# A change to a kernel

A Trainium2 kernel in raw Bass. Each change is traced through the code before it is run; then its result is given, and at the end why.

## The inputs

From the reference program:

~~~python
D_MODEL = 1024
BATCH = 1
SEQ = 1024
DEPTH = 2
GRID_W = 64
CTX_LEN = 256
CHUNK = 64
LN_EPS = 1e-5
GLA_WIDTH = D_MODEL // 2
GLA_HEADS = 4
GLA_DV = GLA_WIDTH // GLA_HEADS
GLA_DK = GLA_DV // 2
GLA_GATE_RANK = 16
GLA_GATE_NORM = 16.0
GLA_SIZES = (GLA_HEADS * GLA_DK, GLA_HEADS * GLA_DK, GLA_WIDTH, GLA_WIDTH, GLA_GATE_RANK, GLA_GATE_RANK)
GLA_COLS = sum(GLA_SIZES)
RWKV_WIDTH = D_MODEL // 2
RWKV_HEAD_DIM = 64
RWKV_HEADS = RWKV_WIDTH // RWKV_HEAD_DIM
RWKV_DECAY_RANK = 64
RWKV_ICLR_RANK = 64
RWKV_DECAY_SCALE = 0.6065306597
RWKV_GN_EPS = 64e-5
RWKV_SIZES = (RWKV_WIDTH, RWKV_WIDTH, RWKV_WIDTH, RWKV_WIDTH, RWKV_DECAY_RANK, RWKV_DECAY_RANK, RWKV_ICLR_RANK, RWKV_ICLR_RANK)
RWKV_COLS = sum(RWKV_SIZES)
EVEN_IN = GLA_COLS + RWKV_COLS
EVEN_OUT = GLA_WIDTH + RWKV_WIDTH
MLSTM_INNER = 2 * D_MODEL
MLSTM_HEADS = 4
MLSTM_DH = MLSTM_INNER // MLSTM_HEADS
QKV_BLOCK = 4
CONV_K = 3
kernel_name = 'hybrid_gla_rwkv7_mlstm_prefix_flow_block'
~~~

The reference program's inputs, by name, type and shape:

~~~text
x: float32 [1, 1024, 1024]
c: float32 [1, 1024]
ctx: float32 [1, 256, 1024]
c_ctx: float32 [1024]
mod_w: float32 [2, 1024, 3072]
mod_b: float32 [2, 3072]
ln_g: float32 [2, 1024]
ln_b: float32 [2, 1024]
e_w_in: float32 [1, 1024, 3872]
e_w_out: float32 [1, 1024, 1024]
gla_wa2_f: float32 [1, 16, 256]
gla_ba_f: float32 [1, 256]
gla_wa2_b: float32 [1, 16, 256]
gla_ba_b: float32 [1, 256]
gla_norm_g: float32 [1, 128]
rwkv_mu: float32 [1, 2304]
rwkv_w0_f: float32 [1, 512]
rwkv_ww2_f: float32 [1, 64, 512]
rwkv_w0_b: float32 [1, 512]
rwkv_ww2_b: float32 [1, 64, 512]
rwkv_a0_f: float32 [1, 512]
rwkv_wa2_f: float32 [1, 64, 512]
rwkv_a0_b: float32 [1, 512]
rwkv_wa2_b: float32 [1, 64, 512]
rwkv_k_k: float32 [1, 512]
rwkv_k_a: float32 [1, 512]
rwkv_r_k: float32 [1, 512]
rwkv_gn_g: float32 [1, 512]
rwkv_gn_b: float32 [1, 512]
o_w_in: float32 [1, 1024, 4096]
o_w_out: float32 [1, 2048, 1024]
ml_conv_w: float32 [1, 3, 3, 1, 2048]
ml_conv_b: float32 [1, 2048]
ml_wq: float32 [1, 512, 4, 4]
ml_wk: float32 [1, 512, 4, 4]
ml_wv: float32 [1, 512, 4, 4]
ml_wi_f: float32 [1, 6144, 4]
ml_bi_f: float32 [1, 4]
ml_wf_f: float32 [1, 6144, 4]
ml_bf_f: float32 [1, 4]
ml_wi_b: float32 [1, 6144, 4]
ml_bi_b: float32 [1, 4]
ml_wf_b: float32 [1, 6144, 4]
ml_bf_b: float32 [1, 4]
ml_norm_g: float32 [1, 2048]
ml_skip: float32 [1, 2048]
~~~

## The kernel

This version passes the check below. Parts that the changes do not touch are left out, as marked.

~~~python
from contextlib import ExitStack, contextmanager
import numpy as np
import concourse.bass as bass
from concourse import mybir
F32 = mybir.dt.float32
F32R = mybir.dt.float32r
I32 = mybir.dt.int32
ALU = mybir.AluOpType
ACT = mybir.ActivationFunctionType
P = 128
D = 1024
CTX = 256
SEQ = 1024
T = CTX + SEQ
KT = D // P
GRID_W = 64
ROWS = SEQ // GRID_W
CH = 128
NCH = T // CH
CTXCH = CTX // CH
# ... lines 21 to 34 left out
ORDER = [list(range(NCH)), list(range(CTXCH - 1, -1, -1)) + list(range(NCH - 1, CTXCH - 1, -1))]
# ... lines 36 to 62 left out
        n += v.shape[1]
    return at, [at["neg"][0], at["parted16"][0], at["heads"][0], at["score"][0], n]
class Names:
    pass
def fresh(G, name):
    G.count += 1
    return f"{name}_{G.count}"
@contextmanager
def phase(nc, names):
    with ExitStack() as ctx:
        handles = [ctx.enter_context(nc.semaphore(n)) for n in names.split()]
        with nc.Block() as block:
            yield block, dict(zip(names.split(), handles))
        for h in handles:
            nc.sync.sem_clear(h)
        nc.all_engine_barrier(sem_only=True)
class Steps:
    def __init__(self, eng, sem):
        self.eng, self.sem, self.n = eng, sem, 0
    def add(self, ins):
        ins.then_inc(self.sem, 1)
        self.n += 1
        return ins
    def wait(self):
        self.eng.wait_ge(self.sem, self.n)
    def publish(self, ins, sem, value):
        ins.then_inc(sem, 1)
        self.eng.wait_ge(sem, value)
    def link(self, ins):
        self.add(ins)
        self.wait()
def after(names, name):
    return names.index(name) + 1
PAIR_PARAMS = [("rwkv_mu", 0), ("rwkv_mu", 512), ("rwkv_mu", 1024), ("rwkv_mu", 1536), ("rwkv_w0_f", 0),
               ("rwkv_w0_b", 0), ("rwkv_a0_f", 0), ("rwkv_a0_b", 0), ("rwkv_k_k", 0), ("rwkv_k_a", 0),
               ("rwkv_r_k", 0), ("rwkv_gn_g", 0), ("rwkv_gn_b", 0)]
NPAIR = len(PAIR_PARAMS)
(J_MU, J_W0, J_A0, J_KK, J_KA, J_RK, J_GG, J_GB) = (0, 4, 6, 8, 9, 10, 11, 12)
V_MULR = 4 * NPAIR
V_GBA = V_MULR + 2
V_GNG = V_GBA + 4
V_C = V_GNG + 1
TILE_PARAMS = 12
GROUPS4 = 4
GCOLS = 3 * D // GROUPS4
GATE_PIECES = [(2, 512, 256, 0), (3, 0, 512, 256), (3, 512, 256, 768)]
def group_rows(g):
    return slice(32 * g, 32 * g + 32)
def mod_matmuls(pe, PS, bank, cond, modw, k):
    for off, n in ((0, 512), (512, 256)):
        for g in range(GROUPS4):
            last = pe.matmul(PS[group_rows(g), bank + off // 512, 0:n], cond[:, k, :],
                             modw[:, g * GCOLS + off:g * GCOLS + off + n], start=(k == 0), stop=(k == KT - 1))
    return last
def mod_turn(pe, G, bank, modrow):
    for i in range(GCOLS // P):
        last = pe.transpose(G.PS[:, bank + i // 4, (i % 4) * P:(i % 4 + 1) * P], modrow[:, i * P:(i + 1) * P], G.c("ident"))
    return last
def mod_columns(dve, G, bank, layer):
    src = G.PS[:, bank:bank + 2, :].rearrange("p a b -> p (a b)")[:, 0:GCOLS].rearrange("p (i g r) -> p g i r", g=GROUPS4, r=32)
    dve.tensor_copy(G.modc[:, layer, 0:12].rearrange("p (g i) w -> p g i w", g=2), src[:, 0:2, :, 0:2])
    return dve.tensor_copy(G.modc[:, layer, 12:16], src[:, 2, 0:4, 0:2])
def gate_matmul(pe, G, out, modrow, w, piece):
    g, at, n, _ = GATE_PIECES[piece]
    q = slice(32 * g, 32 * g + 2)
    return pe.matmul(out[:, 0:n], G.c("pick")[q, w * P:(w + 1) * P], modrow[q, at:at + n], start=True, stop=True)
def load_mod_bias(eng, A, modb, layer, sem):
    for g in range(GROUPS4):
        v = A.p["mod_b"][layer:layer + 1, g * GCOLS:(g + 1) * GCOLS]
        for i in range(2):
            eng.dma_start(modb[32 * g + i:32 * g + i + 1, :], v).then_inc(sem, 16)
def front_phase(nc, A, G, xnat, hi, lo, w, wlr, win):
    with ExitStack() as ctx:
        def sb(n, s):
            return ctx.enter_context(nc.sbuf_tensor(n, s, F32))
        bufs = (sb("modw", [P, 4, 2 * D]), sb("modb", [P, GCOLS]), sb("modrow", [P, GCOLS]), sb("gate", [P, 2, D]), sb("turn_out", [P, 4, 512]),
                sb("param_rows", [P, 3, P]), sb("cond_rows", [16, P]), sb("cols1", [P, 2, P]))
        front_program(nc, A, G, xnat, hi, lo, w, wlr, win, *[b[:] for b in bufs])
def front_program(nc, A, G, xnat, hi, lo, w, wlr, win, modw, modb, modrow, gates_sb, full, rows, c_rows, cols1):
    PS = G.PS
# ... lines 143 to 152 stand in the diff
        def low_part(eng, n):
            k, at, m = jobs[n]
            eng.wait_ge(s["hi_ok"], n + 1)
            eng.tensor_tensor(lo[:, k, at:at + m], full[:, n % 4, 0:m], hi[:, k, at:at + m].bitcast(F32),
                              ALU.subtract).then_inc(s["lo_pool" if n % 2 else "lo_dve"], 1)
        @block.sync
        def _(sp):
            def load(i):
                if i >= 4:
                    sp.wait_ge(s["mod_k"], i - 3)
                if i < KT:
                    sp.dma_start(ring[i % 4], A.mod_w[0, i * P:(i + 1) * P, 0:2 * D]).then_inc(ring_in[i % 4], 16)
                else:
                    k = 2 * (i - KT)
                    sp.dma_start(ring[i % 4].rearrange("p (k n) -> p k n", k=2),
                                 A.mod_w[0, k * P:(k + 2) * P, 2 * D:].rearrange("(k p) n -> p k n", p=P)).then_inc(ring_in[i % 4], 16)
# ... lines 169 to 176 stand in the diff
            sp.dma_start(wlr[:], win[:, :, GLR:GLR + 32]).then_inc(s["small_in"], 16)
            sp.wait_ge(s["cols_sb"], 3)
            for h in range(2):
                sp.dma_start(A.cols1_d[8 * h:8 * h + 8].rearrange("i p j -> p i j"),
                             cols1[:, h, 0:8 * TILE_PARAMS].rearrange("p (i j) -> p i j", i=8)).then_inc(s["stored"], 16)
            sp.dma_start(A.cols0_d.rearrange("i p j -> p i j"),
                         G.vc[:, 0:V_MULR].rearrange("p (i j) -> p i j", i=4)).then_inc(s["stored"], 16)
            for g in range(2):
                sp.wait_ge(s["gate_sb"], 3 * (g + 1))
                sp.dma_start(A.gates_d[g], gate[g]).then_inc(s["stored"], 16)
            sp.wait_ge(s["stored"], 5 * 16)
            sp.wait_ge(s["w_in"], 16)
            sp.wait_ge(s["small_in"], 16)
        @block.tensor
        def _(pe):
            def shift_scale(k):
                pe.wait_ge(ring_in[k % 4], 16 * (k // 4 + 1))
                for off, n, groups in ((0, 512, (0, 1, 2)), (512, 256, (0, 1))):
                    for g in groups:
                        last = pe.matmul(PS[group_rows(g), off // 512, 0:n], G.cond[:, k, :], ring[k % 4][:, g * GCOLS + off:g * GCOLS + off + n],
                                         start=(k == 0), stop=(k == KT - 1))
                last.then_inc(s["mod_k"], 1)
                return last
            def gates(i):
                x = KT + i
                pe.wait_ge(ring_in[x % 4], 16 * (x // 4 + 1))
                for j in range(2):
                    k = 2 * i + j
                    for g, off, n, _ in GATE_PIECES:
                        at = j * D + g * GCOLS + off - 2 * D
                        last = pe.matmul(PS[group_rows(g), 2 + off // 512, 0:n], G.cond[:, k, :], ring[x % 4][:, at:at + n],
                                         start=(k == 0), stop=(k == KT - 1))
                last.then_inc(s["mod_k"], 1)
            pe.wait_ge(s["consts"], 16)
            pe.wait_ge(s["c_in"], 32)
            pe.transpose(PS[:, 6, 0:16], c_rows, G.c("ident")[0:16, 0:16]).then_inc(s["c_ps"], 1)
            pe.wait_ge(s["cond_sb"], 1)
            for k in range(KT):
                shift_scale(k)
# ... lines 216 to 223 stand in the diff
                    last = pe.transpose(PS[:, 4 + n % 4, i * P:(i + 1) * P], xnat[:, at // P + i, k * P:(k + 1) * P], G.c("ident"))
                last.then_inc(s["turned"], 1)
                if n == COLS_AT:
                    pe.wait_ge(s["rows_in"], 16 * n_rows)
                    pe.transpose(PS[:, 0, 0:V_C], rows[0:V_C, 0, :], G.c("ident")[0:V_C, 0:V_C])
                    q = 8 * TILE_PARAMS
                    for h in range(2):
                        turned = pe.transpose(PS[:, 0, P * (h + 1):P * (h + 1) + q], rows[0:q, 1 + h, :], G.c("ident")[0:q, 0:q])
                    turned.then_inc(s["cols"], 1)
                if n in GATES_AT:
                    gates(GATES_AT[n])
                if PIECES_AT <= n < PIECES_AT + 6:
                    j = n - PIECES_AT
                    if j == 0:
                        pe.wait_ge(s["gate_row"], 2)
                        pe.wait_ge(s["cols_sb"], 3)
                    if j >= 2:
                        pe.wait_ge(s["gate_sb"], j - 1)
                    gate_matmul(pe, G, PS[:, j % 2, :], modrow, j // 3, j % 3).then_inc(s["gate_ps"], 1)
        @block.scalar
        def _(act):
            act.dma_start(c_rows[0:8, :], A.p["c"][0].rearrange("(i n) -> i n", n=P)).then_inc(s["c_in"], 16)
            act.dma_start(c_rows[8:16, :], A.p["c_ctx"].rearrange("(i n) -> i n", n=P)).then_inc(s["c_in"], 16)
            act.wait_ge(s["zeroed"], 3)
            load_mod_bias(act, A, modb, 0, s["modb_in"])
            act.wait_ge(s["c_ps"], 1)
            act.activation(G.cond[:, :, 0:2].rearrange("p k w -> p w k"), PS[:, 6, 0:16].rearrange("p (w k) -> p w k", w=2),
                           ACT.Silu).then_inc(s["cond_sb"], 1)
            for j, (name, at) in enumerate(PAIR_PARAMS):
                act.dma_start(rows[j:j + 3 * NPAIR + 1:NPAIR, 0, :],
                              A.p[name][0, at:at + 512].rearrange("(i n) -> i n", n=P)).then_inc(s["rows_in"], 16)
            act.dma_start(rows[V_MULR:V_MULR + 2, 0, :],
                          A.p["rwkv_mu"][0, 2048:2304].rearrange("(i n) -> i n", n=P)).then_inc(s["rows_in"], 16)
            for d, name in enumerate(("gla_ba_f", "gla_ba_b")):
                act.dma_start(rows[V_GBA:V_GBA + 4, 0, 64 * d:64 * d + 64],
                              A.p[name][0].rearrange("(i n) -> i n", n=64)).then_inc(s["rows_in"], 16)
            act.dma_start(rows[V_GNG:V_GNG + 1, 0, :], A.p["gla_norm_g"]).then_inc(s["rows_in"], 16)
            one = [A.p["ml_conv_w"][0, t // 3, t % 3, 0] for t in range(9)] + \
                [A.p[n][0] for n in ("ml_conv_b", "ml_norm_g", "ml_skip")]
            for j, v in enumerate(one):
                v = v.rearrange("(h i n) -> h i n", h=2, n=P)
                for h in range(2):
                    act.dma_start(rows[j:j + 7 * TILE_PARAMS + 1:TILE_PARAMS, 1 + h, :], v[h]).then_inc(s["rows_in"], 16)
            for n, (k, at, m) in enumerate(jobs):
                act.wait_ge(s["taken"], n + 1)
                act.activation(hi[:, k, at:at + m], full[:, n % 4, 0:m], ACT.Copy).then_inc(s["hi_ok"], 1)
                if PIECES_AT <= n < PIECES_AT + 6:
                    j = n - PIECES_AT
                    _, _, size, to = GATE_PIECES[j % 3]
                    act.wait_ge(s["gate_ps"], j + 1)
                    act.activation(gate[j // 3][:, to:to + size], PS[:, j % 2, 0:size], ACT.Copy).then_inc(s["gate_sb"], 1)
        @block.gpsimd
        def _(pool):
            for n in range(1, len(jobs), 2):
                low_part(pool, n)
        @block.vector
        def _(dve):
            dve.memset(modb, 0.0).then_inc(s["zeroed"], 1)
            dve.memset(G.cond[:], 0.0).then_inc(s["zeroed"], 1)
            dve.memset(modrow, 0.0).then_inc(s["zeroed"], 1)
            dve.wait_ge(s["zeroed"], 3)
            dve.wait_ge(s["modb_in"], 16 * 2 * GROUPS4)
            dve.wait_ge(s["mod_k"], KT)
            ps = PS[:, 0:2, :].rearrange("p a b -> p (a b)")
            dve.tensor_tensor(modrow[0:64], ps[0:64, 0:GCOLS], modb[0:64], ALU.add)
            dve.tensor_tensor(modrow[64:96, 0:512], ps[64:96, 0:512], modb[64:96, 0:512], ALU.add).then_inc(s["mod_row"], 1)
            dve.wait_ge(s["vec_ps"], 1)
            mod_columns(dve, G, 4, 0).then_inc(s["vec_sb"], 1)
            dve.wait_ge(s["vec_sb"], 1)
            dve.tensor_scalar(G.modc[:, 0, 8:16], G.modc[:, 0, 8:16], 1.0, None, ALU.add).then_inc(s["vec_sb"], 1)
            dve.wait_ge(s["vec_sb"], 2)
            for n, (k, at, m) in enumerate(jobs):
                which = 1 if at < CTX else 0
                dve.wait_ge(s["turned"], n + 1)
                if n >= 4:
                    dve.wait_ge(s["lo_pool" if n % 2 else "lo_dve"], n // 2 - 1)
                dve.tensor_scalar(full[:, n % 4, 0:m], PS[:, 4 + n % 4, 0:m], G.modc[:, 0, 8 + k, which:which + 1],
                                  G.modc[:, 0, k, which:which + 1], ALU.mult, ALU.add).then_inc(s["taken"], 1)
                if n % 2:
                    low_part(dve, n - 1)
                if n == COLS_AT + 2:
                    dve.wait_ge(s["cols"], 1)
                    dve.tensor_copy(G.vc[:, 0:V_C], PS[:, 0, 0:V_C]).then_inc(s["cols_sb"], 1)
                    q = 8 * TILE_PARAMS
                    for h in range(2):
                        dve.tensor_copy(cols1[:, h, 0:q], PS[:, 0, P * (h + 1):P * (h + 1) + q]).then_inc(s["cols_sb"], 1)
                if n == ROWS_AT:
                    dve.wait_ge(s["mod_k"], LOADS)
                    gs = PS[:, 2:4, :].rearrange("p a b -> p (a b)")
                    dve.tensor_tensor(modrow[64:96, 512:GCOLS], gs[64:96, 512:GCOLS], modb[64:96, 512:GCOLS], ALU.add).then_inc(s["gate_row"], 1)
                    dve.tensor_tensor(modrow[96:128], gs[96:128, 0:GCOLS], modb[96:128], ALU.add).then_inc(s["gate_row"], 1)
def modulate_split(nc, G, layer, xnat, hi, lo, full, first_loads, n_first, first_high, first_low):
    PS = G.PS
    jobs = [(k, at, w) for k in range(KT) for at, w in ((0, CTX), (CTX, 512), (CTX + 512, 512))]
    with phase(nc, "w_in small_in turned taken hi_ok lo_dve lo_pool w_hi w_lo") as (block, s):
        def low_part(eng, n):
            k, at, w = jobs[n]
# ... lines 321 to 329 left out
        def _(pe):
            for n, (k, at, w) in enumerate(jobs):
                if n >= 4:
                    pe.wait_ge(s["taken"], n - 3)
                for i in range(w // P):
                    last = pe.transpose(PS[:, n % 4, i * P:(i + 1) * P], xnat[:, at // P + i, k * P:(k + 1) * P], G.c("ident"))
                last.then_inc(s["turned"], 1)
        @block.vector
        def _(dve):
            for n, (k, at, w) in enumerate(jobs):
# ... lines 340 to 348 left out
        def _(act):
            for n, (k, at, w) in enumerate(jobs):
# ... lines 351 to 355 left out
        def _(pool):
            for n in range(1, len(jobs), 2):
# ... lines 358 to 393 left out
MIXED0 = [n for n, t in enumerate(TILES0) if t[0] in ("wl", "al", "k", "r", "v", "g")]
POSTED0 = [n for n, t in enumerate(TILES0) if t[0] in ("wl", "g")]
STORED0 = [n for n, t in enumerate(TILES0) if t[0] not in ("wl", "al")]
# ... lines 397 to 400 left out
for _p in range(4):
    _b = PREP_AT + PREP_TILES * _p
    PREP_PE[_b, 0], PREP_PE[_b, 1] = [("w0", _p)], [("a0", _p)] + ([("blk1", _p - 1)] if _p else [])
    PREP_PE[_b, 2] = [("bonus", _p - 1)] if _p else []
    PREP_PE[_b + 1, 0], PREP_PE[_b + 1, 1], PREP_PE[_b + 1, 2] = [("w1", _p)], [("a1", _p)], [("ksum", _p)]
# ... lines 406 to 413 left out
def values_phase(nc, A, G, hi, lo, free, win, w, wh, wl, wvh, wvl, wlr):
    sizes = np.cumsum([0, 2 * T, 2 * 3 * D, GCOLS, GCOLS]).tolist()
# ... lines 416 to 419 left out
    sems = ("w_in0 w_in1 first_hi first_lo hi_ok lo_pool lr_ps lg_ok m_in0 m_in1 mod_k zeroed modb_in mod_row vec_ps vec_sb gate_ps gate_sb "
            "v_ps v_sb v_out0 v_out1 small step")
    with phase(nc, sems) as (block, s):
# ... lines 423 to 426 left out
        def _(sp):
# ... lines 428 to 447 left out
            for m in range(NCH):
                if m + 2 < KT:
                    sp.wait_ge(s["mod_k"], m + 1)
# ... lines 451 to 460 left out
        def _(pe):
            def mod(k):
                pe.wait_ge(m_in[k % 2], 16 * (k // 2 + 1))
                mod_matmuls(pe, PS, 6, G.cond, modw[:, k % 2], k).then_inc(s["mod_k"], 1)
# ... lines 465 to 475 left out
            for m in range(NCH):
# ... lines 477 to 488 left out
                if m == KT:
                    pe.wait_ge(s["mod_row"], 1)
                    mod_turn(pe, G, 6, modrow).then_inc(s["vec_ps"], 1)
            for j in range(3):
                if j == 0:
                    pe.wait_ge(s["vec_sb"], 1)
# ... lines 495 to 498 left out
        def _(act):
            act.activation(wvh[:, :, 0:P], w[:, 0], ACT.Copy).then_inc(s["first_hi"], 1)
            act.wait_ge(s["zeroed"], 1)
            load_mod_bias(act, A, modb, 1, s["modb_in"])
# ... lines 503 to 527 left out
        def _(dve):
            step = Steps(dve, s["step"])
            dve.memset(modb, 0.0).then_inc(s["zeroed"], 1)
            dve.wait_ge(s["modb_in"], 16 * 2 * GROUPS4)
            dve.wait_ge(s["mod_k"], KT)
            dve.tensor_tensor(modrow, PS[:, 6:8, :].rearrange("p a b -> p (a b)")[:, 0:GCOLS], modb, ALU.add).then_inc(s["mod_row"], 1)
            dve.wait_ge(s["vec_ps"], 1)
            step.link(mod_columns(dve, G, 6, 1))
            dve.tensor_scalar(G.modc[:, 1, 8:16], G.modc[:, 1, 8:16], 1.0, None, ALU.add).then_inc(s["vec_sb"], 1)
            for j, (_, _, n, at) in enumerate(GATE_PIECES):
                dve.wait_ge(s["gate_ps"], j + 1)
                dve.tensor_copy(gate[:, at:at + n], PS[:, 6 + j % 2, 0:n]).then_inc(s["gate_sb"], 1)
def project_phase(nc, A, G, xnat, hi, lo, LW, LA):
    win = A.p["e_w_in"][0].rearrange("(k p) n -> p k n", p=P)
    with ExitStack() as ctx:
        def sb(n, s, t=F32):
            return ctx.enter_context(nc.sbuf_tensor(n, s, t))
        free = xnat[:].rearrange("p c d -> p (c d)")
        w = sb("w_in0", [P, 2, KT, P])
        wlr = sb("w_lr", [P, KT, 32])
        front_phase(nc, A, G, xnat, hi, lo, w, wlr, win)
# ... lines 549 to 551 left out
        with nc.sbuf_tensor("w_v_hi", [P, KT, 4 * P], F32R) as wvh, nc.sbuf_tensor("w_v_lo", [P, KT, 4 * P], F32R) as wvl:
# ... lines 553 to 558 left out
        PL = sb("PL", [P, 2, NCH])
        half, ka1 = sb("half", [P, 2]), sb("ka1", [P, 4])
# ... lines 561 to 581 left out
        sems = ("w_in0 w_in1 hi_ok lo_ok prod evicted mixed posted stored0 stored1 step consts lr_in k_in r_in v_in "
                "pp_ps by_act by_dve sq_ok c_ok ln_ok root e_ok pl_ok ready0 ready1 rk_ok kh_ok st0 st1 st_pl st_bonus pstep half_ok blk_st")
        with phase(nc, sems) as (block, s):
# ... lines 585 to 604 left out
            def _(sp):
# ... lines 606 to 614 left out
                def load_wab(p):
                    if p:
                        sp.wait_ge(s["pp_ps"], PREP_SEQ.index(("a1", p - 1, 2)) + 1)
                    for d in range(2):
                        for i, x in enumerate(("rwkv_ww2_", "rwkv_wa2_")):
                            sp.dma_start(wab[64 * d:64 * d + 64, i], A.p[x + "fb"[d]][0][:, p * P:(p + 1) * P]).then_inc(s["lr_in"], 16)
                def prep_io(n):
# ... lines 622 to 626 left out
                    if k == 0:
                        if p == 0:
                            load_wab(0)
                        if p:
                            sp.wait_ge(s["kh_ok"], p)
                            sp.dma_start(K, A.v0_d[p - 1]).then_inc(s["v_in"], 16)
                            for i, (at, x) in enumerate(((S_AT, sg[1]), (S_BT, kk), (S_KT, kt[1]), (S_RT, rt[1]))):
# ... lines 634 to 645 left out
                    elif k == 4:
# ... lines 647 to 650 left out
                        for i, (at, x) in enumerate(((S_BT, aa[0]), (S_RT, rt[0]), (S_AT, sg[0]), (S_KT, kt[0]))):
                            sp.wait_ge(ready[0], 4 * p + i + 1)
                            put(p, 0, at, x)
                sp.dma_start(G.cst_pair[:], A.consts[:, G.ends[2]:G.ends[3]]).then_inc(s["consts"], 16)
# ... lines 655 to 675 left out
            def _(pe):
# ... lines 677 to 708 left out
                for n in range(last + 1):
# ... lines 710 to 714 left out
                    for i in range(3):
# ... lines 716 to 718 left out
                        for name, p in PREP_PE.get((n, i), []):
                            if name == "w0":
                                pe.wait_ge(s["lr_in"], 64 * (p + 1))
                                if p == 0:
                                    pe.wait_ge(s["posted"], count(POSTED0, 0))
                                    pe.wait_ge(s["mixed"], 2)
                                    pe.wait_ge(s["consts"], 16)
# ... lines 726 to 738 left out
            def _(act):
# ... lines 740 to 758 left out
                def exponents(p):
# ... lines 760 to 762 left out
                    for d in range(2):
                        act.wait_ge(s["c_ok"], 2 * p + d + 1)
                        act.activation(kt[d], rt[d], ACT.Exp, scale=DEC, bias=half[:, 1:2])
                        ends = rt[d].rearrange("p (c t) -> p c t", t=CH)[:, :, (CH - 1) * (1 - d)]
                        act.activation(PL[:, d], ends, ACT.Exp, scale=-DEC).then_inc(s["pl_ok"], 1)
                        act.activation(sg[d], sg[d], ACT.Exp, scale=-DEC, bias=half[:, 0:1])
                        act.wait_ge(s["pl_ok"], 2 * p + d + 1)
                        act.activation(rt[d], rt[d], ACT.Exp, scale=-DEC, bias=half[:, 0:1]).then_inc(s["e_ok"], 1)
# ... lines 771 to 808 left out
            def _(dve):
# ... lines 810 to 820 left out
                dve.memset(half[:, 0:1], HALF).then_inc(s["half_ok"], 1)
                dve.memset(half[:, 1:2], -HALF).then_inc(s["half_ok"], 1)
# ... lines 823 to 923 left out
def rwkv_units(nc, A, G):
    with ExitStack() as ctx:
        def sb(n, s):
            return ctx.enter_context(nc.sbuf_tensor(n, s, F32))
# ... lines 928 to 940 left out
        PL, cols = sb("PL_all", [P, 4, 2, NCH]), sb("pair_cols_all", [P, 4, NPAIR])
# ... lines 942 to 944 left out
        sems = (loads + " consts once zero bx_ps bx_sb kx_ps kx_sb rk_sb nat_ps nat_sb z_ps z_sb rel_in inv_ok zt_ok zu_st zt_st x_in y32_ps y32_sb "
# ... lines 946 to 962 left out
        with phase(nc, sems) as (block, s):
            ld = [s[f"ld{c}"] for c in range(NCH)]
            @block.sync
            def _(sp):
# ... lines 967 to 988 left out
                def blocks_back(n):
                    def back(dst, src, k):
                        sp.dma_start(dst, src[10 * k:10 * k + 10].rearrange("b s t -> s b t")).then_inc(s["x_in"], 16)
# ... lines 992 to 1014 left out
                def gla_in():
# ... lines 1016 to 1019 left out
                    sp.dma_start(G.cst0[:], A.consts[:, G.ends[1]:G.ends[2]]).then_inc(s["gla_in"], 16)
                sp.dma_start(G.cst_rwkv[:], A.consts[:, G.ends[3]:G.ends[4]]).then_inc(s["consts"], 16)
# ... lines 1022 to 1026 left out
                sp.dma_start(cols[:], A.cols0_d.rearrange("a p j -> p a j")).then_inc(s["once"], 16)
# ... lines 1028 to 1052 left out
            def _(pe):
                def scores(m, x, bank):
                    n, c = chunk(m)
                    for d in range(2):
                        for j, y in enumerate((S_AT, S_RT)):
# ... lines 1058 to 1078 left out
                def nat(m):
# ... lines 1080 to 1082 left out
                    for i, x in enumerate((S_BT, S_BT + P, S_KT, S_KT + P)):
                        pe.transpose(PS[:, 4, i * P:(i + 1) * P], part(c, x), G.c("ident"))
                    for i, x in enumerate((S_AT, S_AT + P, S_V)):
# ... lines 1086 to 1098 left out
                def y32(n):
                    pe.wait_ge(s["x_in"], 224 * (n + 1))
# ... lines 1101 to 1248 left out
                def score_stage(n):
                    p = (n - 3) // 2 if n % 2 and n >= 3 else None
                    for j, m in enumerate(half_chunks(n)):
# ... lines 1252 to 1263 left out
                def use_stage(n):
# ... lines 1265 to 1276 left out
                    for j, m in enumerate(half_chunks(n)):
# ... lines 1278 to 1302 left out
            def _(act):
# ... lines 1304 to 1348 left out
                def score_stage(n):
                    for j, m in enumerate(half_chunks(n)):
# ... lines 1351 to 1353 left out
                def use_stage(n):
# ... lines 1355 to 1358 left out
                    for j, m in enumerate(half_chunks(n)):
# ... lines 1360 to 1406 left out
            def _(dve):
# ... lines 1408 to 1475 left out
                def final(p, i):
# ... lines 1477 to 1481 left out
                    step.link(dve.tensor_scalar(yc[:, t], yc[:, t], cols[:, p, J_GG:J_GG + 1], cols[:, p, J_GB:J_GB + 1], ALU.mult, ALU.add))
                    step.link(dve.tensor_tensor(yc[:, t], yc[:, t], bonus[:, t], ALU.add))
                    dve.tensor_tensor(yc[:, t], yc[:, t], sG[:, t], ALU.mult).then_inc(s["fin"], 1)
                def score_stage(n):
                    p = (n - 3) // 2 if n % 2 and n >= 3 else None
                    for j, m in enumerate(half_chunks(n)):
# ... lines 1488 to 1497 left out
                def use_stage(n):
# ... lines 1499 to 1507 left out
                    for j, m in enumerate(half_chunks(n)):
# ... lines 1509 to 1513 left out
                dve.wait_ge(s["consts"], 16)
# ... lines 1515 to 1533 left out
def gla_units(nc, A, G):
    with ExitStack() as ctx:
        def sb(n, s):
            return ctx.enter_context(nc.sbuf_tensor(n, s, F32))
# ... lines 1538 to 1552 left out
        sems = ("zero s_zero eps_ok lgr_ok st_in0 st_in1 nat_in gv_in0 gv_in1 x_ps x_sb gate_ok log_ok sum_ok turned qd_ex kd_ex qd_ok kd_ok base_ps base_sb "
                "kn_ps kn_sb vr_ps vr_sb dist expd x_ok scored far_sb near_sb merged blk_sb outer chain o_ps o_sb squared var_ps ln_ok root y_ok "
                "stored0 stored1 step act_step")
        def levels(h):
            return [(h * NLEV + lv, b) for lv, b in enumerate(LEVELS)]
# ... lines 1558 to 1575 left out
        with phase(nc, sems) as (block, s):
# ... lines 1577 to 1616 left out
            def _(pe):
                def gates(h):
# ... lines 1619 to 1621 left out
                    for i, (off, m) in enumerate(PIECES):
# ... lines 1623 to 1637 left out
                def turn(h):
# ... lines 1639 to 1644 left out
                    for j in range(3):
                        if j == 2:
                            pe.wait_ge(s["kn_sb"], 3 * h + 1)
                        for i, c in enumerate(chunks(j)):
                            last = pe.transpose(PS[:, prep_bank(j), i * P:(i + 1) * P], kd[:, c * CH:(c + 1) * CH], G.c("ident"))
                        last.then_inc(s["kn_ps"], 1)
                def flip(h):
# ... lines 1652 to 1655 left out
                    for j in range(3):
                        if j == 2:
                            pe.wait_ge(s["vr_sb"], 3 * h + 1)
                        for i, n in enumerate(chunks(j)):
# ... lines 1660 to 1759 left out
            def _(act):
                step = Steps(act, s["act_step"])
                def gate_in(h):
                    if h:
                        act.wait_ge(s["sum_ok"], h)
                    for i, (off, m) in enumerate(PIECES):
# ... lines 1766 to 1872 left out
            def _(pool):
                def backward(h):
# ... lines 1875 to 1882 left out
                    for j, dst in enumerate((q, k)):
                        for i, (lo, hi) in enumerate(TURNED):
# ... lines 1885 to 2025 left out
def out0_phase(nc, A, G, w_out, x_of, xnew, extra):
    with ExitStack() as ctx:
        def sb(n, s, t=F32):
            return ctx.enter_context(nc.sbuf_tensor(f"{n}0", s, t))
        w = sb("w_out", [P, 2, D])
        wh, wl = sb("w_out_hi", [P, KT, D], F32R), sb("w_out_lo", [P, KT, D], F32R)
        y = sb("y_in", [P, 4, 4 * P])
        yh, yl = sb("y_in_hi", [P, 4, 4 * P], F32R), sb("y_in_lo", [P, 4, 4 * P], F32R)
        x = sb("x_res", [P, 3, D])
        gate, ln = sb("gate_row", [P, 2, D]), sb("ln_row", [P, 2, D])
        r = sb("resid", [P, 4, D])
# ... lines 2037 to 2042 left out
        sems = ("y_in0 y_in1 y_in2 y_in3 t_in0 t_in1 w_in0 w_in1 wh_ok wl_ok yh_ok yl_ok th_ok tl_ok row_in x_in0 x_in1 x_in2 used tile_used "
                "taken summed mean_ok root added stored step eps_ok extra_in")
        FIRST = 4
        with phase(nc, sems) as (block, s):
            w_in, t_in = [s["w_in0"], s["w_in1"]], [s["t_in0"], s["t_in1"]]
            y_in, x_in = [s[f"y_in{i}"] for i in range(4)], [s["x_in0"], s["x_in1"], s["x_in2"]]
# ... lines 2049 to 2054 left out
            def _(sp):
# ... lines 2056 to 2069 left out
                def finish(n):
                    sp.wait_ge(s["added"], n + 1)
                    sp.dma_start(A.x1_d[n], xnew[:, n]).then_inc(s["stored"], 16)
                    if n + 3 < NCH:
                        sp.wait_ge(s["summed"], n + 1)
                        sp.dma_start(x[:, n % 3], x_of(n + 3)).then_inc(x_in[n % 3], 16)
                for k in range(KT):
# ... lines 2077 to 2081 left out
                    if k == 3:
                        sp.dma_start(gate[:], A.gates_d[0:2].rearrange("g p n -> p g n")).then_inc(s["row_in"], 16)
                        for i, v in enumerate(("ln_g", "ln_b")):
                            sp.dma_start(ln[:, i], A.p[v][0:1, :].broadcast_to([P, D])).then_inc(s["row_in"], 16)
                        for n in range(3):
                            sp.dma_start(x[:, n], x_of(n)).then_inc(x_in[n], 16)
# ... lines 2088 to 2127 left out
            def _(dve):
                step = Steps(dve, s["step"])
                def take(n):
# ... lines 2131 to 2133 left out
                    gt = gate[:, 1 if n < CTXCH else 0]
                    dve.tensor_tensor(r[:, n % 4], PS[:, 2 * (n % 4):2 * (n % 4) + 2, :].rearrange("p a b -> p (a b)"), gt,
                                      ALU.mult).then_inc(s["taken"], 1)
                def norm(n):
                    i, rn = n % 2, r[:, n % 4]
                    dve.wait_ge(s["taken"], n + 1)
                    dve.wait_ge(x_in[n % 3], 16 * (n // 3 + 1))
# ... lines 2141 to 2207 left out
def out_phase(nc, A, G, layer, yT_d, w_out, n_k, tiles, x_of, xnew, store, extra=None):
    with ExitStack() as ctx:
        def sb(n, s, t=F32):
            return ctx.enter_context(nc.sbuf_tensor(f"{n}{layer}", s, t))
        w = sb("w_out", [P, 2, D])
        wh, wl = sb("w_out_hi", [P, n_k, D], F32R), sb("w_out_lo", [P, n_k, D], F32R)
        y = sb("y_in", [P, YRING, 4 * P])
        yh, yl = sb("y_in_hi", [P, YRING, 4 * P], F32R), sb("y_in_lo", [P, YRING, 4 * P], F32R)
        x = sb("x_res", [P, 3, D])
        n_gate = 2 if layer == 0 else 1
        gate, ln = sb("gate_row", [P, n_gate, D]), sb("ln_row", [P, 2, D])
        r = sb("resid", [P, 4, D])
# ... lines 2220 to 2225 left out
        sems = ("y_in0 y_in1 y_in2 w_in0 w_in1 wh_ok wl_ok yh_ok yl_ok yl_late row_in x_in0 x_in1 x_in2 used taken summed mean_ok root added "
# ... lines 2227 to 2231 left out
        with phase(nc, sems) as (block, s):
            stored, w_in = [s["stored0"], s["stored1"]], [s["w_in0"], s["w_in1"]]
            y_in, x_in = [s["y_in0"], s["y_in1"], s["y_in2"]], [s["x_in0"], s["x_in1"], s["x_in2"]]
# ... lines 2235 to 2245 left out
            def _(sp):
# ... lines 2247 to 2253 left out
                def finish(n):
                    sp.wait_ge(s["added"], n + 1)
                    sp.dma_start(store(tiles[n]), xnew[:, n % ring]).then_inc(stored[n % 2], 16)
                    if n + 3 < len(tiles):
                        sp.wait_ge(s["summed"], n + 1)
                        sp.dma_start(x[:, n % 3], x_of(tiles[n + 3])).then_inc(x_in[n % 3], 16)
                for g in range(len(groups)):
                    for k in range(n_k):
# ... lines 2262 to 2267 left out
                        if g == 0 and k == 3:
                            sp.dma_start(gate[:], A.gates_d[2 * layer:2 * layer + n_gate].rearrange("g p n -> p g n")).then_inc(s["row_in"], 16)
                            for i, v in enumerate(("ln_g", "ln_b")):
                                sp.dma_start(ln[:, i], A.p[v][layer:layer + 1, :].broadcast_to([P, D])).then_inc(s["row_in"], 16)
                            for n in range(3):
                                sp.dma_start(x[:, n], x_of(tiles[n])).then_inc(x_in[n], 16)
# ... lines 2274 to 2284 left out
            def _(pe):
                for g, m in enumerate(groups):
# ... lines 2287 to 2305 left out
            def _(dve):
                step = Steps(dve, s["step"])
                def take(g):
# ... lines 2309 to 2311 left out
                    for n in range(starts[g], starts[g] + groups[g]):
                        gt = gate[:, 1 if (layer == 0 and tiles[n] < CTXCH) else 0]
# ... lines 2314 to 2317 left out
                def norm(n):
                    i, rn = n % 2, r[:, n % 4]
                    dve.wait_ge(s["taken"], n + 1)
                    dve.wait_ge(x_in[n % 3], 16 * (n // 3 + 1))
# ... lines 2322 to 2387 left out
def mlstm_inputs(nc, A, G, B):
    TILES = NT1
    with ExitStack() as ctx:
        def sb(n, s, t=F32):
            return ctx.enter_context(nc.sbuf_tensor(n, s, t))
# ... lines 2393 to 2401 left out
        cols, wqkv, wg = B.cols, B.wqkv, B.wg
# ... lines 2403 to 2424 left out
        sems = ("zero w_in0 w_in1 hi_ok lo_ok bd_ok bdt_ps bdt_sb fold_ps fold_sb bqk_sb xm_ps xm_sb padded "
                "z_ps z_sb conv_ok xc_ok kh_ok kl_ok q_ps qh_ok ql_ok v_ps v_sb gate_ps gate_sb step z_st v_st0 v_st1 x_st0 x_st1 k_st q_st")
        with phase(nc, sems) as (block, s):
# ... lines 2428 to 2458 left out
            def _(pe):
# ... lines 2460 to 2496 left out
                def q_part(t):
# ... lines 2498 to 2510 left out
                    for j, x in enumerate((xc, xm)):
# ... lines 2512 to 2598 left out
            def _(dve):
# ... lines 2600 to 2624 left out
                for t in range(TILES):
# ... lines 2626 to 2630 left out
                    col = [cols[:, t, j:j + 1] for j in range(TILE_PARAMS)]
# ... lines 2632 to 2659 left out
SEEN = NCH + CTXCH + 1
TURN_BANKS = [0, 1, 2, 3, 7]
def mlstm_heads(nc, A, G, B):
    def uses(d, c):
        return [j for j in range(NCH) if j < CTXCH or (j <= c if d == 0 else j >= c)]
    def slot(d, c, j):
        return j if d == 0 else c + 1 + (j if j < CTXCH else CTXCH + j - c)
# ... lines 2667 to 2670 left out
    with ExitStack() as ctx:
        def sb(n, s, t=F32):
            return ctx.enter_context(nc.sbuf_tensor(n, s, t))
# ... lines 2674 to 2677 left out
        cols, floor = sb("head_cols", [P, 2, NCH, HEADS1, 2]), sb("floor", [P, 2, NCH, HEADS1])
# ... lines 2679 to 2695 left out
        sems = ("zero rows_in rows_in2 bias_in x_ok l_ok a_ok ga_ok rows_ok gturned cols_ok m_st pcol_in floor_ok gstep gact_step "
                "row_in k_in0 k_in1 k_in2 k_in3 k_in4 q_in0 q_in1 v_in x_in z_in v_hi v_lo w_hi w_lo scored weighted even_done d_ok diag_ok av_ps av_sb mean_ok root normed "
                "turned skip_ok y_half y_ok step stored")
        with phase(nc, sems) as (block, s):
# ... lines 2700 to 2703 left out
            def rows_in(eng, h):
# ... lines 2705 to 2707 left out
            def _(sp):
# ... lines 2709 to 2726 left out
                def load_skip(u):
                    if u:
                        sp.wait_ge(s["stored"], 16 * u)
                    sp.dma_start(sx[:], half_rows(B.xc_d, u)).then_inc(s["x_in"], 16)
# ... lines 2731 to 2735 left out
                for j, n in enumerate(("ml_bi_f", "ml_bf_f", "ml_bi_b", "ml_bf_b")):
# ... lines 2737 to 2749 left out
                rows_in(sp, 0)
# ... lines 2751 to 2773 left out
            def _(pe):
# ... lines 2775 to 2803 left out
                def turn(h, half, scored):
                    pe.wait_ge(s["weighted"], NG * scored)
                    pe.wait_ge(s["normed"], TQ * h + 4 * half + 4)
                    for kt in range(4):
                        for i in range(4):
                            last = pe.transpose(PS[:, 4 + kt, i * P:(i + 1) * P], H[:, 4 * half + i, kt * P:(kt + 1) * P], G.c("ident"))
                        last.then_inc(s["turned"], 1)
                def values(n):
# ... lines 2812 to 2819 left out
                    for d in range(2):
                        seen = uses(d, i + CTXCH)
                        for j in seen:
                            wh, wl = (x[n % 2][:, slot(d, i + CTXCH, j)] for x in (WH, WL))
                            for half, q in enumerate((slice(0, 2 * P + 2), slice(2 * P + 2, 4 * P + 2))):
                                out = PS[:, 2 * d + half, 0:q.stop - q.start]
# ... lines 2826 to 2849 left out
            def _(act):
                gstep = Steps(act, s["gact_step"])
                def root(h, half):
                    act.wait_ge(s["mean_ok"], TQ * h + 4 * half + 4)
                    t = slice(4 * half, 4 * half + 4)
                    act.activation(rs[:, 0, t], mv[:, t, 1], ACT.Sqrt, bias=eps[:]).then_inc(s["root"], 1)
                def decay(n):
                    h, i = n // TQ, n % TQ
                    c = i + CTXCH
# ... lines 2859 to 2863 left out
                    for d in range(2):
                        for j in uses(d, c):
                            arg = dg[:, n % 2, d] if j == c else Mrow[:, d, i * P:(i + 1) * P]
                            last = act.activation(W[:, n % 2, slot(d, c, j)], arg, ACT.Exp, bias=cols[:, d, j, h, 0:1])
                    last.then_inc(s["d_ok"], 1)
                    if i == TQ - 1 and h + 1 < HEADS1:
                        act.wait_ge(s["d_ok"], n + 1)
                        rows_in(act, h + 1)
# ... lines 2872 to 2888 left out
                for a in (0, 1):
                    gate_rows_in(act, a, s["rows_in"])
# ... lines 2891 to 2899 left out
                act.activation(floor[:], cols[:, :, :, :, 1], ACT.Exp).then_inc(s["floor_ok"], 1)
# ... lines 2901 to 2924 left out
            def _(dve):
                step = Steps(dve, s["step"])
                gstep = Steps(dve, s["gstep"])
                def gates():
                    dve.wait_ge(s["bias_in"], 64)
                    dve.wait_ge(s["rows_in"], 128)
# ... lines 2931 to 2952 left out
                def gate_columns():
                    for bank in range(5):
                        dve.wait_ge(s["gturned"], bank + 1)
                        for j in range(2):
# ... lines 2957 to 2960 left out
                            for d in range(2):
                                src = PS[:, TURN_BANKS[bank], ks[0] * P:(ks[-1] + 1) * P].rearrange("p (c r) -> p c r", r=P)[:, :, 64 * d:64 * d + 4]
                                last = dve.tensor_copy(cols[:, d, c0:c0 + len(ks), :, j], src)
# ... lines 2964 to 2978 left out
                def skip(u):
                    if u == 0:
                        dve.wait_ge(s["pcol_in"], 16)
                    dve.wait_ge(s["x_in"], 16 * (u + 1))
                    for kt in range(4):
                        dve.tensor_scalar(sx[:, kt], sx[:, kt], pcol[:, 4 * (u // 2) + kt, 11:12], None, ALU.mult).then_inc(s["skip_ok"], 1)
                def weigh(m, g, a):
                    n, x = 2 * m + a, NG * m + g
                    c = n % TQ + CTXCH
# ... lines 2988 to 3004 left out
                def collect(n):
                    h, i = n // TQ, n % TQ
                    c = i + CTXCH
# ... lines 3008 to 3018 left out
                    for half in range(2):
                        step.add(dve.tensor_scalar(H[:, i, 2 * P * half:2 * P * half + 2 * P], PS[:, half, 0:2 * P], den[:, 0, 1:2], None, ALU.mult))
                    step.wait()
                    for half in range(2):
                        hh = H[:, i, 2 * P * half:2 * P * half + 2 * P]
                        ins = dve.scalar_tensor_tensor(hh, PS[:, 2 + half, 0:2 * P], den[:, 1, 1:2], hh, ALU.mult, ALU.add)
                        if half:
# ... lines 3026 to 3030 left out
                def normalize(h, half):
                    t = slice(4 * half, 4 * half + 4)
                    dve.wait_ge(s["root"], 2 * h + half + 1)
                    step.link(dve.reciprocal(rs[:, 0, t], rs[:, 0, t]))
                    step.link(dve.scalar_tensor_tensor(rs[:, 1, t], mv[:, t, 0], -1.0, rs[:, 0, t], ALU.mult, ALU.mult))
                    for i in range(4 * half, 4 * half + 4):
                        dve.tensor_scalar(H[:, i], H[:, i], rs[:, 0, i:i + 1], rs[:, 1, i:i + 1], ALU.mult, ALU.add).then_inc(s["normed"], 1)
                def take(h, half):
                    dve.wait_ge(s["skip_ok"], 8 * h + 4 * half + 4)
                    for kt in range(4):
                        dve.wait_ge(s["turned"], 8 * h + 4 * half + kt + 1)
                        dve.scalar_tensor_tensor(sx[:, kt], PS[:, 4 + kt, :], pcol[:, 4 * h + kt, 10:11], sx[:, kt],
                                                 ALU.mult, ALU.add).then_inc(s["y_half"], 1)
                def finish(h, half):
                    dve.wait_ge(s["z_in"], 16 * (2 * h + half + 1))
                    for kt in range(4):
                        dve.wait_ge(s["y_half"], 8 * h + 4 * half + kt + 1)
# ... lines 3048 to 3097 left out
def build(nc, inputs, out):
    A = Names()
    A.p = inputs
    A.x, A.ctx, A.mod_w, A.consts = inputs["x"], inputs["ctx"], inputs["mod_w"], inputs["consts"]
    def scratch(name, shape):
        return nc.dram_tensor(name, shape, F32, kind="Internal").ap()
    A.gates_d = scratch("gates_d", (3, P, D))
    A.cols0_d = scratch("cols0_d", (4, P, NPAIR))
    A.cols1_d = scratch("cols1_d", (NT1, P, TILE_PARAMS))
    A.lg_d = scratch("lg_d", (32, T))
    A.yT_d = scratch("yT_d", (KT, P, T))
    A.x1_d = scratch("x1_d", (NCH, P, D))
    A.r0_d, A.k0_d, A.v0_d, A.g0_d = (scratch(n, (4, P, T)) for n in ("r0_d", "k0_d", "v0_d", "g0_d"))
    A.gq_d, A.gk_d, A.gg_d = scratch("gq_d", (2, P, T)), scratch("gk_d", (2, P, T)), scratch("gg_d", (4, P, T))
    A.blk_d, A.inv_d, A.invt_d = (scratch(n, (HALVES, 2, 40, 32, 32)) for n in ("blk_d", "inv_d", "invt_d"))
    A.in_d, A.pl_d, A.bonus_d = scratch("in_d", (4, NCH, P, S_V - S_AT)), scratch("pl_d", (4, P, 2 * NCH)), scratch("bonus_d", (4, P, T))
    A.gv_d = scratch("gv_d", (P, NCH, 4 * P))
    at, ends = const_layout()
    with ExitStack() as ctx:
        def sb(n, s):
            return ctx.enter_context(nc.sbuf_tensor(n, s, F32))
        G = Names()
        G.count = 0
        G.PS = ctx.enter_context(nc.psum_tensor("PS", [P, 8, 512], F32))
# ... lines 3122 to 3137 left out
        with ExitStack() as early:
            G.cst_pair = early.enter_context(nc.sbuf_tensor("cst_pair", [P, G.ends[3] - G.ends[2]], F32))
            with nc.sbuf_tensor("LW", [P, T], F32) as LW, nc.sbuf_tensor("LA", [P, T], F32) as LA:
                with nc.sbuf_tensor("cond", [P, KT, 32], F32) as G.cond, nc.sbuf_tensor("xnat", [P, NCH, D], F32) as xnat:
                    with nc.sbuf_tensor("h0_hi", [P, KT, T], F32R) as hi, nc.sbuf_tensor("h0_lo", [P, KT, T], F32R) as lo:
                        project_phase(nc, A, G, xnat, hi, lo, LW, LA)
# ... lines 3144 to 3148 left out
        B = Names()
        G.cst_late = sb("cst_late", [P, G.ends[1] - G.ends[0]])
        B.gates = sb("gates1", [P, LRT])
        with ExitStack() as c1:
            B.cols, B.wqkv, B.wg = (c1.enter_context(nc.sbuf_tensor(n, [P, NT1] + x, F32))
                                    for n, x in (("tile_cols", [TILE_PARAMS]), ("wqkv", [3, 4]), ("w_gates", [3, 4, 4])))
            def maps_in(eng, sem, part):
                if part == 0:
                    eng.dma_start(B.cols[:], A.cols1_d.rearrange("i p j -> p i j")).then_inc(sem, 16)
                    eng.dma_start(G.cst_late[:], A.consts[:, G.ends[0]:G.ends[1]]).then_inc(sem, 16)
                if part == 1:
                    for j, n in enumerate(("ml_wq", "ml_wk", "ml_wv")):
# ... lines 3161 to 3167 left out
            xnew = c1.enter_context(nc.sbuf_tensor("xnew", [P, NCH, D], F32))
            def x_of(t):
                return (A.ctx if t < CTXCH else A.x)[0, (t % CTXCH if t < CTXCH else t - CTXCH) * P:][:P]
# ... lines 3171 to 3175 left out
        with nc.sbuf_tensor("xlast", [P, 2, D], F32) as xlast:
            out_phase(nc, A, G, 1, B.y_d, A.p["o_w_out"][0], NT1, list(range(CTXCH, NCH)), lambda t: A.x1_d[t], xlast,
                      lambda t: out[0, (t - CTXCH) * P:(t - CTXCH + 1) * P, :])
# ... lines 3179 to 3187 left out
def load_consts(nc, A, G, pieces):
    with phase(nc, "in_ok") as (block, s):
        @block.sync
        def _(sp):
            for dst, a, b in pieces:
                sp.dma_start(dst[:], A.consts[:, a:b]).then_inc(s["in_ok"], 16)
            sp.wait_ge(s["in_ok"], 16 * len(pieces))
_INS = ['x', 'c', 'ctx', 'c_ctx', 'mod_w', 'mod_b', 'ln_g', 'ln_b', 'e_w_in', 'e_w_out', 'gla_wa2_f',
# ... lines 3196 to 3200 left out
def kernel(**inputs):
# ... lines 3202 to 3205 left out
    for name in _INS + ["consts"]:
        a = np.concatenate(list(constants().values()), 1) if name == "consts" else inputs[name]
# ... lines 3208 to 3210 left out
    out = nc.dram_tensor("out_0_dram", (1, SEQ, D), F32, kind="ExternalOutput").ap()
# ... lines 3212 to 3214 left out
~~~

## The check

Each version is built for the chip and then run in the instruction-level simulator with its race detector on. The run must end, and the outputs must be finite and agree with the reference within bounds. A version can fail by a data race, a semaphore race, a deadlock, NaN or inf, wrong values, a read of memory that it has not written, or a refusal by the build. The simulator fills memory that was never written with NaN and refuses most reads of bytes that still belong to an earlier tile.

## Change 1, to the kernel above

~~~diff
--- before.py
+++ after.py
@@ -143,10 +143,10 @@
     gate, ring = [gates_sb[:, i] for i in range(2)], [modw[:, i] for i in range(4)]
     LOADS = KT + KT // 2
     jobs = [(k, at, n) for k in range(KT) for at, n in ((0, CTX), (CTX, 512), (CTX + 512, 512))]
-    GATES_AT = {6: 0, 8: 1, 11: 2, 13: 3}
-    ROWS_AT, PIECES_AT, COLS_AT = 15, 17, 3
+    GATES_AT = {9: 0, 11: 1, 13: 2, 15: 3}
+    ROWS_AT, PIECES_AT, COLS_AT = 16, 18, 4
     n_rows = NPAIR + 1 + 2 + 1 + 2 * TILE_PARAMS
-    sems = ("consts x_in c_in c_ps rows_in zeroed modb_in w0 w1 w2 w3 mod_k cols cols_sb cond_sb mod_ps mod_row vec_ps vec_sb gates_ps gate_row "
+    sems = ("consts x_in0 x_in1 c_in c_ps rows_in zeroed modb_in w0 w1 w2 w3 mod_k cols cols_sb cond_sb mod_ps mod_row vec_ps vec_sb gates_ps gate_row "
             "gate_ps gate_sb stored w_in small_in turned taken hi_ok lo_dve lo_pool")
     with phase(nc, sems) as (block, s):
         ring_in = [s[f"w{i}"] for i in range(4)]
@@ -169,8 +169,9 @@
             sp.dma_start(G.cst[:], A.consts[:, 0:G.ends[0]]).then_inc(s["consts"], 16)
             for i in range(KT):
                 load(i)
-            sp.dma_start(xnat[:, 0:CTXCH, :], A.ctx[0].rearrange("(c p) d -> p c d", p=P)).then_inc(s["x_in"], 16)
-            sp.dma_start(xnat[:, CTXCH:NCH, :], A.x[0].rearrange("(c p) d -> p c d", p=P)).then_inc(s["x_in"], 16)
+            for i, half in enumerate((slice(0, D // 2), slice(D // 2, D))):
+                sp.dma_start(xnat[:, 0:CTXCH, half], A.ctx[0][:, half].rearrange("(c p) d -> p c d", p=P)).then_inc(s[f"x_in{i}"], 16)
+                sp.dma_start(xnat[:, CTXCH:NCH, half], A.x[0][:, half].rearrange("(c p) d -> p c d", p=P)).then_inc(s[f"x_in{i}"], 16)
             for i in range(KT, LOADS):
                 load(i)
             sp.dma_start(w[:, 0], win[:, :, GV:GV + P]).then_inc(s["w_in"], 16)
@@ -216,8 +217,9 @@
             pe.wait_ge(s["mod_row"], 1)
             mod_turn(pe, G, 4, modrow).then_inc(s["vec_ps"], 1)
             pe.wait_ge(s["vec_sb"], 1)
-            pe.wait_ge(s["x_in"], 32)
             for n, (k, at, m) in enumerate(jobs):
+                if n % (len(jobs) // 2) == 0:
+                    pe.wait_ge(s[f"x_in{2 * n // len(jobs)}"], 32)
                 if n >= 4:
                     pe.wait_ge(s["taken"], n - 3)
                 for i in range(m // P):
~~~

### Trace

**Step 1. Hunks.**
- Hunk 1: `GATES_AT` becomes {9:0, 11:1, 13:2, 15:3}. `ROWS_AT, PIECES_AT, COLS_AT` become 16, 18, 4. These place PE work on banks 0 to 3, DVE writes of `modrow`, and ACT reads of banks 0 and 1. Semaphore `x_in` becomes `x_in0` and `x_in1`.
- Hunk 2: the two loads of `xnat` become four, split at column 512, each pair on its own semaphore.
- Hunk 3: the single `x_in` wait before the PE loop becomes a wait inside it when `n % 12 == 0`.

**Step 2. Are the new DMAs legal and complete?** Half 0 is columns 0:512 and half 1 is 512:1024. Chunks 0:2 come from ctx and 2:10 from x, so the four loads cover `xnat` exactly once. Source `A.x[0][:, half]` is [1024, 512]. The rearrangement splits only rows, giving [128, 8, 512], which matches `xnat[:, 2:10, half]`. The ctx pair is [128, 2, 512] on both sides. Both are F32 from the SP queue, with no cast. The later dims step within a partition's row, so dim 0 alone selects partitions. Runs are 2 KiB, ten per partition in all, far from any descriptor limit.

**Step 3. Does each transpose wait for its own half?** `jobs` has 8 × 3 = 24 entries, so `len(jobs) // 2` is 12.
- n=0: index 0 // 24 = 0, wait `x_in0` ≥ 32.
- n=11: k=3, columns 384:512, still half 0.
- n=12: index 24 // 24 = 1, wait `x_in1` ≥ 32; k=4, columns 512:640.
- n=23: k=7, columns 896:1024, half 1.

Two DMAs share each semaphore, 16 each. The Trainium skill's DMA page warns that an intermediate count does not say which data landed when DMAs share a semaphore. Here the wait asks for 32, the full total of both, and no third DMA increments it. With one semaphore per half, half 1's completions cannot fill half 0's count.

**Step 4. Does anything else use `x_in`?** `front_program` is printed whole once the diff lines are placed. DVE, ACT and Pool never touch `xnat`. The old name appears in no other wait there. Both new semaphores are waited to their totals by PE before the phase ends, so the later clears and the reuse of `xnat` as `free` come after all four DMAs have landed.

**Step 5. Can SP's order deadlock?** `load(7)` waits `mod_k` ≥ 4, met by `shift_scale(3)`, which needs only ring slot 3. The x loads follow without a wait. `load(8)` to `load(11)` wait `mod_k` 5 to 8, all from `shift_scale`, which precedes the PE loop. No SP load depends on a `gates` call. Load 8 fills slot 0 after `shift_scale(4)`, that slot's second user.

**Step 6. `COLS_AT` 4.** PE after job 4 waits `rows_in` ≥ 16 × 41. Counting ACT's loads: 13 + 1 + 2 + 1 + 24 = 41, all issued before ACT's job loop and depending on no job. PE then writes bank 0, columns 0:59, 128:224 and 256:352. Could DVE still be reading bank 0 for `modrow`? PE has waited `mod_row` and then `vec_sb` before the loop. DVE now copies at n = 6, after `turned` ≥ 7 and `cols` ≥ 1. For PE to reach job 6 it needs `taken` ≥ 3, which DVE gives earlier. No cycle exists.

**Step 7. Gates.** PE runs `gates(0..3)` after jobs 9, 11, 13 and 15. Each waits `ring_in[i]` ≥ 48: loads i, i+4 and i+8 give exactly that. `mod_k` goes 9, 10, 11, 12. Outputs are bank 2 quadrant 3, bank 3 quadrant 2 and bank 3 quadrant 3, with `start` only at k=0. Does another matmul clear the written-bits between jobs 9 and 15? Transposes in this interval use banks 4 to 7, since the bank-0 cols work ended at job 4 and the pieces begin at 18. The three open groups occupy distinct bank and quadrant pairs, so by the Trainium skill's PSUM page their first-matmul clears do not meet.

**Step 8. `ROWS_AT` 16.** DVE at job 16 waits `mod_k` ≥ 12. PE issues `gates(3)` before job 16's transposes and needs at most `taken` ≥ 12 at job 15, already available to DVE's progress. DVE adds banks 2 and 3 into `modrow[64:96, 512:768]` and `modrow[96:128]`, then `gate_row` reaches 2. Is an earlier PE read of `modrow` still open? `mod_turn` completed before `vec_ps`, which DVE waited for. `modb` is in since `modb_in`.

**Step 9. `PIECES_AT` 18.** j = 0..5 falls at n = 18..23, and 23 is the last job, so all six occur. At n=18 PE waits `gate_row` 2, produced at DVE job 16, which needs PE only through job 16. It also waits `cols_sb` 3, closing bank 0 against the DVE copies of job 6. For bank reuse, j=2 waits `gate_sb` 1, and j=5 waits `gate_sb` 4, given by ACT at n=21 after `taken` ≥ 22. PE has already issued job 21's transpose by then.

At n=23 ACT issues the `hi` copy with its `hi_ok` increment first, so Pool and DVE are not held by the `gate_ps` ≥ 6 wait. PE gives it after job 23, for which `taken` ≥ 20 suffices.

**Step 10. Tail.** SP waits `gate_sb` ≥ 3 and ≥ 6, then `stored` ≥ 80: two cols1 stores, one cols0 and two gates make five. The last gate copy is therefore complete before its own store and phase end, even though it now follows the last job. `modrow` and bank 1 have no later writer in the phase.

**Step 11. Concurrent bank use.** DVE reads bank 0 at job 6 while PE writes 4 to 7, and PE's next bank-0 write is at job 18. DVE reads banks 2 and 3 at job 16, after the last PE write there. Of banks 0 and 1, ACT reads bank j%2 while PE may write only the other. The job banks keep the `taken` ≥ n-3 guard. Semaphores grow by one and no buffer grows.

**Step 12. Forecast.** No fault was found. The riskiest new access is job 12's read of `xnat` columns 512 and up, closed by the wait `x_in1` ≥ 32. Next is the last piece at n=23, closed by `gate_ps` 6 and SP's `gate_sb` 6. The version should pass.

Verdict before the run: it passes the check (chance of passing: 95 in 100).

### Result

The version passed the check. It also gave the right result on a Trainium2 chip.

## Why change 1 passed

A near version failed with a semaphore race:

~~~text
SemaphoreRace: PE (I-153) waits for semaphore $101 x_in >= 32, which can be met by SP (I-65) (incremented it to 16), SP (I-66) (incremented it to 32) and also by SP (I-67) (incremented it to 48), SP (I-68) (incremented it to 64): on hardware the wait may pass after either.
~~~

From that version to this one:

~~~diff
--- before.py
+++ after.py
@@ -147,5 +147,5 @@
     ROWS_AT, PIECES_AT, COLS_AT = 16, 18, 4
     n_rows = NPAIR + 1 + 2 + 1 + 2 * TILE_PARAMS
-    sems = ("consts x_in c_in c_ps rows_in zeroed modb_in w0 w1 w2 w3 mod_k cols cols_sb cond_sb mod_ps mod_row vec_ps vec_sb gates_ps gate_row "
+    sems = ("consts x_in0 x_in1 c_in c_ps rows_in zeroed modb_in w0 w1 w2 w3 mod_k cols cols_sb cond_sb mod_ps mod_row vec_ps vec_sb gates_ps gate_row "
             "gate_ps gate_sb stored w_in small_in turned taken hi_ok lo_dve lo_pool")
     with phase(nc, sems) as (block, s):
@@ -170,7 +170,7 @@
             for i in range(KT):
                 load(i)
-            for half in (slice(0, D // 2), slice(D // 2, D)):
-                sp.dma_start(xnat[:, 0:CTXCH, half], A.ctx[0][:, half].rearrange("(c p) d -> p c d", p=P)).then_inc(s["x_in"], 16)
-                sp.dma_start(xnat[:, CTXCH:NCH, half], A.x[0][:, half].rearrange("(c p) d -> p c d", p=P)).then_inc(s["x_in"], 16)
+            for i, half in enumerate((slice(0, D // 2), slice(D // 2, D))):
+                sp.dma_start(xnat[:, 0:CTXCH, half], A.ctx[0][:, half].rearrange("(c p) d -> p c d", p=P)).then_inc(s[f"x_in{i}"], 16)
+                sp.dma_start(xnat[:, CTXCH:NCH, half], A.x[0][:, half].rearrange("(c p) d -> p c d", p=P)).then_inc(s[f"x_in{i}"], 16)
             for i in range(KT, LOADS):
                 load(i)
@@ -220,5 +220,5 @@
             for n, (k, at, m) in enumerate(jobs):
                 if n % (len(jobs) // 2) == 0:
-                    pe.wait_ge(s["x_in"], 32 * (2 * n // len(jobs) + 1))
+                    pe.wait_ge(s[f"x_in{2 * n // len(jobs)}"], 32)
                 if n >= 4:
                     pe.wait_ge(s["taken"], n - 3)
~~~

Jobs 0 to 11 together read the ctx and x loads of columns 0:512, and the one wait at job 0 must find both landed. The place most likely to break is the split of `xnat` into four DMAs. In the near version all four incremented `x_in`, and PE waited for 32 and later 64. The message says the wait `x_in >= 32` of I-153 can be met by SP I-65 and I-66, and also by I-67 and I-68.

The rule is in the message and agrees with the Trainium skill's DMA page. A DMA's 16 comes in separate engine increments, and DMAs in flight together can fill each other's count. Engine completions of the second half could therefore make up 32 while part of the first half was still missing.

Here `.then_inc(s[f"x_in{i}"], 16)` gives each half its own semaphore, and `pe.wait_ge(s[f"x_in{2 * n // len(jobs)}"], 32)` asks for its full total, 2 × 16. At n=0 the index is 0; at n=12 it is 24 // 24 = 1. No other increment can meet either wait. The kernel before the change also shared one `x_in`, but only two DMAs used it and the single wait took their whole total of 32.

The trace in hindsight. Step 3 decided it: the full total of 32 on each half's own semaphore, with no third DMA on it. Step 2 is false in "ten per partition in all": ten chunks in two halves make 20 runs of 2 KiB, ten for each half. Step 11 is false in "while PE writes 4 to 7": once `taken` is 7, PE can pass job 9 and run `gates(0)`, so banks 2 and 3 may be written too; DVE's copy reads bank 0, so the conclusion stands. Step 9 is false in "for which `taken` ≥ 20 suffices": that is only job 23's own wait, while the last piece also waits `gate_sb` ≥ 4, which ACT gives after `taken` ≥ 22; DVE reaches 22 without that piece, so there is still no cycle. The counts of 41 row loads, `ring_in` 48 and `stored` 80 hold. The passing run settles the doubts about the moved `GATES_AT`, `ROWS_AT`, `PIECES_AT` and `COLS_AT` for the check, and the chip run gave the right result. No step rested on left-out lines.

To carry over. When a load is split so that compute can start on the first part, check that each wait asks for the full total of every DMA on its semaphore whose increments are ordered neither after the wait nor after the increments that it counts; a partial total of those can be met by the later part.
